# A change to a kernel

A Trainium2 kernel in raw Bass. Each change is traced through the code before it is run; then its result is given, and at the end why.

## The inputs

From the reference program:

~~~python
D_MODEL = 1024
BATCH = 1
SEQ = 256
DEPTH = 2
HEAD_DIM = 64
MOBA_HEADS = D_MODEL // (2 * HEAD_DIM)
NSA_HEADS = D_MODEL // (2 * HEAD_DIM)
NSA_KV_GROUPS = 2
NSA_HPG = NSA_HEADS // NSA_KV_GROUPS
MOBA_BLOCK = 256
MOBA_TOPK = 3
CMP_LEN = 32
CMP_STRIDE = 16
SLC_BLOCK = 64
SLC_TOPN = 16
WINDOW = 512
Q_CHUNK = 128
RMS_EPS = 1e-6
NEG = -1e9
FORCE_BONUS = 1e4
MOBA_W = MOBA_HEADS * HEAD_DIM
NSA_W = NSA_HEADS * HEAD_DIM
KV_W = NSA_KV_GROUPS * HEAD_DIM
SPLITS = [MOBA_W] * 4 + [NSA_W] + [KV_W] * 6 + [3 * NSA_HEADS] + [NSA_W]
D_IN = sum(SPLITS)
GRID_W = 64
NA_HEADS = 16
NA_HEAD_DIM = D_MODEL // NA_HEADS
NA_WIN_H = 8
NA_WIN_W = 16
MLA_HEADS = 16
MLA_Q_LORA = D_MODEL // 4
MLA_KV_LORA = D_MODEL // 8
MLA_NOPE = 64
MLA_ROPE = 32
MLA_V = 64
ROPE_THETA = 10000.0
Q_BLOCK = 128
FFN_DIM = 2816
N_EXPERTS = 8
TOP_K = 2
EXPERT_DIM = 1792
NORM_EPS = 1e-6
_drawn_inputs = setup_inputs
def setup_inputs(seed=0):
    out = dict(first_inputs(seed))
    for name, value in second_inputs(seed + 1).items():
        if name != "x":
            out[name + "_2"] = value
    return out
def setup_inputs(seed=0):
    import zlib
    import numpy as np
    out = dict(_drawn_inputs(seed))
    spreads = {}
    factors = {'pe_k': 8.0,
     'na_rpb_2': 8.0,
     'mla_q_norm_2': 8.0,
     'mla_kv_norm_2': 8.0,
     'final_norm_2': 5.639}
    for name, (base, spread) in spreads.items():
        noise = np.random.default_rng([zlib.crc32(name.encode()), seed]).standard_normal(out[name].shape)
        drawn = base * np.exp(spread * noise) if base else spread * noise
        out[name] = __import__('jax').numpy.asarray(drawn.astype(out[name].dtype))
    for name, factor in factors.items():
        out[name] = (out[name] * factor).astype(out[name].dtype)
    return out
~~~

## The kernel

This version passes the check below. Parts that the changes do not touch are left out, as marked.

~~~python
from contextlib import ExitStack
import numpy as np
import concourse.bass as bass
from concourse import mybir
F32 = mybir.dt.float32
F32R = mybir.dt.float32r
ALU = mybir.AluOpType
ACT = mybir.ActivationFunctionType
AX_X = mybir.AxisListType.X
P = 128
D = 1024
S = 256
MT = S // P
KT = D // P
HD = 64
# ... lines 16 to 31 left out
ROUNDS = NEXP + MORE
# ... lines 33 to 148 left out
COUNTS = {
# ... lines 150 to 194 left out
    "fnorm": {"rt": 1},
# ... lines 196 to 202 left out
    "hi": {"lay": 20, "na": 16, "ffn": 33, "mla": 9, "moe": 21, "more": 21},
# ... lines 204 to 210 left out
    "mean_sq": {"lay": 3, "mla": 4, "rt": 2, "end": 3},
# ... lines 212 to 215 left out
    "over": {"go": 1},
# ... lines 217 to 222 left out
    "ranked": {"go": 1},
    "raw_in0": {"pre": 1, "lay0": 5, "lay1": 4, "na": 3, "ffn": 7, "mla": 2, "moe0": 2, "moe1": 3, "moe2": 3, "moe3": 2, "moe4": 3, "moe5": 2, "moe6": 3, "moe7": 3, "more": 2},
    "raw_in1": {"pre": 1, "lay0": 5, "lay1": 4, "na": 3, "ffn": 7, "mla": 2, "moe0": 2, "moe1": 3, "moe2": 2, "moe3": 3, "moe4": 3, "moe5": 2, "moe6": 3, "moe7": 3, "more": 2},
    "raw_in2": {"pre": 1, "lay0": 5, "lay1": 4, "na": 3, "ffn": 7, "mla": 1, "moe0": 3, "moe1": 3, "moe2": 2, "moe3": 3, "moe4": 3, "moe5": 2, "moe6": 3, "moe7": 2, "more": 2},
    "raw_in3": {"pre": 1, "lay0": 5, "lay1": 4, "na": 3, "ffn": 7, "mla": 1, "moe0": 3, "moe1": 3, "moe2": 2, "moe3": 3, "moe4": 2, "moe5": 3, "moe6": 3, "moe7": 2, "more": 3},
    "raw_in4": {"pre": 1, "lay": 4, "na": 4, "ffn": 7, "mla": 1, "moe0": 3, "moe1": 2, "moe2": 3, "moe3": 3, "moe4": 2, "moe5": 3, "moe6": 3, "moe7": 2, "more": 3},
    "raw_in5": {"pre": 1, "lay": 4, "na": 4, "ffn": 6, "mla": 2, "moe0": 3, "moe1": 2, "moe2": 3, "moe3": 3, "moe4": 2, "moe5": 3, "moe6": 2, "moe7": 3, "more": 3},
    "raw_in6": {"pre": 1, "lay": 4, "na": 4, "ffn": 6, "mla": 2, "moe0": 3, "moe1": 2, "moe2": 3, "moe3": 2, "moe4": 3, "moe5": 3, "moe6": 2, "moe7": 3, "more": 3},
    "raw_in7": {"pre": 1, "lay": 4, "na": 4, "ffn": 6, "mla": 2, "moe0": 2, "moe1": 3, "moe2": 3, "moe3": 2, "moe4": 3, "moe5": 3, "moe6": 2, "moe7": 3, "more": 3},
    "raw_used": {"pre": 8, "lay0": 36, "lay1": 32, "na": 28, "ffn": 53, "mla": 13, "moe": 21, "more": 21},
    "rc": {"rt": 1},
    "rexp": {"go": 1},
    "rmax": {"go": 1},
    "router": {"mla": 1, "rt": 1},
# ... lines 237 to 239 left out
    "rp_in0": {"na": 2},
    "rp_in1": {"na": 2},
    "rp_in2": {"na": 2},
    "rp_in3": {"na": 2},
    "rstd": {"lay": 2, "mla": 2, "rt": 2, "end": 2},
    "rstd_x": {"lay": 2, "na": 2, "ffn": 2, "mla": 2},
    "rwb": {"mla": 1},
    "saved": {"rt": 2, "moe": 1, "more": 1},
    "saved_last": {"end": 1},
    "scores": {"lay": 24, "na": 16, "mla": 16},
    "sel": {"go": 2},
    "split_used": {"pre": 4, "lay": 20, "na": 16, "ffn": 33, "mla": 9, "moe": 21, "more": 21},
    "sq": {"lay": 3, "mla": 4, "rt": 2, "end": 3},
# ... lines 253 to 274 stand in the diff
    "y_row1": {"end": 1},
    "y_row2": {"end": 1},
    "y_row3": {"end": 1},
    "y_sb": {"moe": 1, "more": 1},
    "y_sb_last": {"end": 1},
# ... lines 280 to 284 left out
class Signals:
    def __init__(self, nc, ctx):
        self.nc, self.ctx, self.sems, self.made = nc, ctx, {}, {}
    def sem(self, name):
        if name not in self.sems:
            self.sems[name] = self.ctx.enter_context(self.nc.semaphore(name))
        return self.sems[name]
# ... lines 292 to 301 left out
class Count:
    def __init__(self, signals):
        self.sg = signals
# ... lines 305 to 311 left out
    def at(self, name, k, unit=1):
        v = self.sg.value(name, self.phase, self.rep, k)
        assert not isinstance(v, int) or v > 0, (name, self.phase, k, v)
        return self.sg.sem(name), v * unit
    def inc(self, name, unit=1):
        d = self.sg.made.setdefault(name, {})
        if not (isinstance(self.rep, int) and self.rep):
            d[self.phase] = d.get(self.phase, 0) + 1
        self.own[name] = self.own.get(name, 0) + 1
        return self.sg.sem(name), unit
    def last(self, name):
        return self.at(name, self.own[name])
def build(nc, dram):
    ctx = ExitStack()
    with ctx:
        at = [nc.sbuf_base + (-nc.sbuf_base) % 64]
# ... lines 328 to 337 left out
        hh = sb("h_hi", [P, KT, S], F32R)
# ... lines 339 to 346 left out
        ab = sb("ab", [P, 2, KT])
# ... lines 348 to 407 left out
        xn_f = take("xn_f", [P, MT, D])
# ... lines 409 to 413 left out
        sel = nc.alloc_sbuf_tensor_at("sel", [P, ROUNDS, MT, P], F32, offset=ya_at)
# ... lines 415 to 418 left out
        xt = take("xt", [P, D])
        xg = take("xg", [P, KT, P])
        rc = take("rc", [P, dram["rc"].shape[1]])
        row_no, before, token = rc[:, 0:S], rc[:, S:S + P], rc[:, S + P:S + P + MT]
# ... lines 423 to 432 left out
        token_of = integers("token_of", ROUNDS + 1)
# ... lines 434 to 446 left out
        PS = ctx.enter_context(nc.psum_tensor("PS", [P, 8, 512], F32))
# ... lines 448 to 481 left out
        sg = Signals(nc, ctx)
        x_rows = nc.dram_tensor("x_rows", (S, D), F32).ap()
        y_rows = nc.dram_tensor("y_rows", (1 + ROUNDS, P, D), F32).ap()
        settled = sg.sem("settled")
# ... lines 486 to 498 left out
        def na_pairs():
            out = []
            for half in range(2):
                for m in range(MT):
                    for j in range(4):
                        p = 4 * half + j
                        first = 2 * 64 if m == 0 else 0
                        out.append(dict(
# ... lines 507 to 509 left out
                            bias=[rp[:, j, a, first:first + S] for a in range(2)]))
# ... lines 511 to 547 left out
        def _(sp):
# ... lines 549 to 580 left out
            for i, (m, cols) in enumerate(((0, slice(0, D)), (1, slice(0, 512)), (1, slice(512, D)))):
                sp.wait_ge(*e.at("final", i + 1))
                sp.dma_start(dram["out"][:, m, cols], xn_f[:, m, cols]).then_inc(*e.inc("stored", 16))
            sp.wait_ge(*e.at("stored", 3, 16))
        @block.gpsimd
        def _(pool):
# ... lines 587 to 605 left out
            def rstd_halves(col, other, sums, done, name):
                pool.wait_ge(*e.at(sums, 2))
                pool.sem_inc(settled)
                mean(col, col + 1, D, name)
                pool.wait_ge(*e.at(sums, 3))
                pool.sem_inc(settled)
                g.tensor_scalar(st[:, s_ms + other:s_ms + other + 1], st[:, s_sq + other:s_sq + other + 1],
                                1.0 / D, st[:, s_ms + col:s_ms + col + 1], ALU.mult,
# ... lines 614 to 616 left out
                g.tensor_tensor(st[:, s_rs + col:s_rs + col + 1], st[:, s_ms + other:s_ms + other + 1],
# ... lines 618 to 635 left out
            pool.wait_ge(*e.at("xn", 2))
# ... lines 637 to 645 left out
            pool.wait_ge(*e.at("kr", 2))
            for a in range(2):
                r = slice((1 - a) * HD, (2 - a) * HD)
                g.tensor_copy(mk[r, :, a, :], kr[r, :].unsqueeze(1).broadcast_to([HD, 8, S])).then_inc(*e.inc("kr_set"))
# ... lines 650 to 664 stand in the diff
                for m in range(MT):
# ... lines 666 to 675 stand in the diff
            count = overfull(pool)
            for j in range(MORE):
                e.enter("more", j)
                with pool.If(count > j):
                    pool.wait_ge(*e.at("x_turned", 0))
                    g.indirect_dma_start(xt[:], None, x_rows,
                                         bass.IndirectOffsetOnAxis(ap=token_of[:, NEXP + j + 1:NEXP + j + 2], axis=0)
                                         ).then_inc(*e.inc("x_in_rows", 16))
                    pool.wait_ge(*e.at("saved", 1, 16))
# ... lines 685 to 688 left out
            for m in range(MT):
                for i, dst in enumerate((ya, yb)):
                    k = MT * i + m
                    g.indirect_dma_start(dst[:, m, :], None, every_row,
                                         bass.IndirectOffsetOnAxis(ap=row_of[:, k:k + 1], axis=0)
# ... lines 694 to 697 left out
        def _(pe):
            t = nc.tensor
            e = Count(sg)
# ... lines 701 to 712 left out
            def tok_pieces(n, banks, width, first=True, fresh=False):
                for kh in range(2):
                    w = arrived(n + kh)
                    for ks in ((0, 1), (2, 3)) if fresh else ((0, 1, 2, 3),):
                        if fresh:
                            pe.wait_ge(*e.at("h", 2 * kh + ks[-1] // 2 + 1))
                        for m in range(MT):
                            if kh == 0 and ks[0] == 0 and first:
                                bank_free(banks[m])
                            for k in ks:
                                kt = kh * 4 + k
                                lhs = [a[:, kt, m * P:(m + 1) * P] for a in (hh, hl)]
                                rhs = [a[:, k * width:(k + 1) * width] for a in w]
                                last = mm3(PS[:, banks[m], 0:width], lhs, rhs, kt == 0, kt == KT - 1)
# ... lines 727 to 754 left out
            def ada(j):
                pe.wait_ge(*e.at("raw_used", [i for i, s in enumerate(STEPS[e.phase]) if s == ("ada", j, 1)][0] + 1))
# ... lines 757 to 769 left out
            def turn(src, banks_free=4):
# ... lines 771 to 776 left out
                pe.wait_ge(*e.at("xn", 1))
                for b in range(banks_free):
                    part(b, 0)
                pe.wait_ge(*e.at("xn", 2))
# ... lines 781 to 995 left out
            def turn_tokens(k):
                pe.wait_ge(*e.at("x_in_rows", k, 16))
                for kt in range(KT):
                    last = t.transpose(PS[:, 6 + kt // 4, (kt % 4) * P:(kt % 4 + 1) * P],
                                       xt[:, kt * P:(kt + 1) * P], ident)
                last.then_inc(*e.inc("x_turned"))
            def expert(first=False):
# ... lines 1003 to 1033 left out
                for s in range(2, MOE_SLOTS):
                    up(s)
                    if s == (4 if first else 3):
                        turn_tokens(1)
                    turn_act(s - 1)
                    if first and s == 2:
                        e.resume("go")
                        pe.wait_ge(*e.at("sel", 2))
                        tokens_of(3, range(1, ROUNDS))
# ... lines 1043 to 1049 left out
            def tokens_of(bank, cols):
                for c in cols:
                    for m in range(MT):
                        last = t.matmul(PS[:, bank, 32 + c:33 + c], sel[:, c, m, :], token[:, m:m + 1],
                                        start=m == 0, stop=m == MT - 1)
                last.then_inc(*e.inc("tokens"))
            def experts():
                e.enter("go")
                pe.wait_ge(*e.at("rc", 0, 16))
                pe.wait_ge(*e.at("chosen", 0))
                ch = [rw[:, 240 + m * 8:248 + m * 8] for m in range(MT)]
                t.matmul(PS[:, 3, 0:8], before, ch[0], start=True, stop=True)
                t.matmul(PS[:, 3, 8:16], ones[:], ch[0], start=True, stop=False)
                t.matmul(PS[:, 3, 8:16], before, ch[1], start=False, stop=True).then_inc(*e.inc("ranked"))
# ... lines 1064 to 1071 stand in the diff
                    e.enter(p)
                    expert()
                count = overfull(pe)
                with pe.Fori(0, MORE) as rep:
                    e.enter("more", rep)
# ... lines 1077 to 1405 left out
        def _(act):
# ... lines 1407 to 1409 left out
            def hi_to(n):
                for i in range(done[0], min(n, SPLITS[e.phase])):
# ... lines 1412 to 1416 left out
                    a.activation(wh[:, SPL_AT[e.phase][i], :], raw[:, r, :], ACT.Copy).then_inc(*e.inc("hi"))
# ... lines 1418 to 1422 left out
            def square(xn, m, half=None):
                cols, col, name, k = slice(0, D), m, "x", m + 1 - MT
                if half is not None:
                    cols = slice(half * 512, half * 512 + 512)
                    col, name, k = (1, "x_half", 0) if half == 0 else (6, "x", 0)
                act.wait_ge(*e.at(name, k))
                a.activation(xn[:, m, cols], x[:, m, cols], ACT.Square,
                             accum_out=st[:, s_sq + col:s_sq + col + 1]).then_inc(*e.inc("sq_x"))
            def squares_end(xn):
                for i, (m, cols, col) in enumerate(((0, slice(0, D), 0), (1, slice(0, 512), 1), (1, slice(512, D), 6))):
                    act.wait_ge(*e.at("x_last", i + 1))
                    a.activation(xn[:, m, cols], x[:, m, cols], ACT.Square,
                                 accum_out=st[:, s_sq + col:s_sq + col + 1]).then_inc(*e.inc("sq"))
# ... lines 1436 to 1439 left out
            def h_hi():
                def scaled(b):
# ... lines 1442 to 1446 left out
                    for k in range(2):
                        kt = 2 * b + k
                        a.activation(hb[:, kt % 4, :], PS[:, 4 + b, k * S:(k + 1) * S], ACT.Identity,
                                     scale=ab[:, 0, kt:kt + 1], bias=ab[:, 1, kt:kt + 1]).then_inc(*e.inc("hb_act"))
                def hi(b):
                    a.activation(hh[:, 2 * b:2 * b + 2, :], hb[:, (2 * b) % 4:(2 * b) % 4 + 2, :],
                                 ACT.Copy).then_inc(*e.inc("h_hi"))
                act.wait_ge(*e.at("ab", 1))
# ... lines 1455 to 1467 left out
            def ada_out(j, buf):
                act.wait_ge(*e.at("ada_sum", PARTS[e.phase].index(j) + 1))
                j6 = j % 6
                if j6 < 4:
                    ins = a.activation(modc[:, buf, j6 * 4:j6 * 4 + 4], PS[:, 3, 0:4], ACT.Copy)
                else:
                    ins = a.activation(gate[buf][:, (j6 - 4) * 512:(j6 - 3) * 512], PS[:, 3, :], ACT.Copy)
                ins.then_inc(*e.inc("bank3"))
            def summed(n):
                act.wait_ge(*e.at("split_used", n + 2))
            def ffn():
                for s in range(FFN_SLOTS):
# ... lines 1480 to 1482 left out
                    for f in range(2):
# ... lines 1484 to 1486 left out
                        a.activation(hb[:, q % 4, :], PS[:, gbank(q), 0:S], ACT.Tanh,
                                     scale=0.5).then_inc(*e.inc("tanh"))
                    for f in range(2):
# ... lines 1490 to 1493 left out
                        a.activation(ah[:, s % 2, f, :], hb[:, q % 4, :], ACT.Copy).then_inc(*e.inc("act_hi"))
# ... lines 1495 to 1502 left out
            def x_f():
                act.wait_ge(*e.at("x_turned", 1))
                if e.phase != "go":
                    act.wait_ge(*e.at("x_lo", 0))
                for kt in range(KT):
                    ins = a.activation(xg[:, kt, :], PS[:, 6 + kt // 4, (kt % 4) * P:(kt % 4 + 1) * P], ACT.Identity,
                                       scale=ab[:, 0, kt:kt + 1], bias=ab[:, 1, kt:kt + 1])
                    if kt % 4 == 3:
                        ins.then_inc(*e.inc("x_f"))
            def x_hi():
                for i in range(2):
                    act.wait_ge(*e.at("x_f", i + 1))
                    a.activation(hh[:, 4 * i:4 * i + 4, 0:P], xg[:, 4 * i:4 * i + 4, :],
                                 ACT.Copy).then_inc(*e.inc("x_hi"))
            def keep_rows(block, name="y_sb"):
                for c in range(2):
                    ins = a.activation(ysb[:, c * 512:(c + 1) * 512], PS[:, 4 + c, :], ACT.Copy)
                ins.then_inc(*e.inc(name))
                act.wait_ge(*e.last(name))
                return act.dma_start(y_rows[block], ysb[:])
            def expert(block):
                def act_hi(s):
                    act.wait_ge(*e.at("act_turned", s + 1))
                    a.activation(eh[:, s % 4, :, :], PS[:, 2, 0:S].rearrange("p (k s) -> p k s", k=2),
                                 ACT.Copy).then_inc(*e.inc("act_hi"))
                hi_to(2)
                act.wait_ge(*e.at("split_used", 0))
                keep_rows(block).then_inc(*e.inc("saved", 16))
                for s in range(MOE_SLOTS):
# ... lines 1532 to 1534 left out
                    a.activation(hb[:, s % 2, :], PS[:, s % 2, 0:S], ACT.Tanh, scale=0.5).then_inc(*e.inc("tanh"))
# ... lines 1536 to 1538 left out
                    if s == (5 if e.phase == "moe0" else 4):
                        x_f()
                act.wait_ge(*e.at("saved", 1, 16))
                x_hi()
                hi_to(SPLITS[e.phase])
                act_hi(MOE_SLOTS - 1)
            def experts():
# ... lines 1546 to 1553 stand in the diff
                    e.enter(p)
                    done[0] = 0
                    expert(1 + i)
                act.wait_ge(*e.at("rows_set", 0, 16))
                act.wait_ge(*e.at("over", 0))
                count = overfull(act)
                with act.Fori(0, MORE) as rep:
                    e.enter("more", rep)
# ... lines 1562 to 1567 left out
                for m in range(MT):
                    act.wait_ge(*e.at("row_w", 1))
                    act.wait_ge(*e.at(f"y_row{m}", 1, 16))
                    a.activation(ya[:, m, :], ya[:, m, :], ACT.Copy,
                                 scale=rows[:, 80 + m:81 + m]).then_inc(*e.inc("ya"))
# ... lines 1573 to 1577 left out
            a.activation(cs[:], c2, ACT.Tanh, scale=0.5).then_inc(*e.inc("cs_tanh"))
# ... lines 1579 to 1596 left out
            def layer(l):
# ... lines 1598 to 1605 left out
                def scaled_q(s, dst, table):
                    act.wait_ge(*e.at("lc_in", 0, 16))
                    for f in range(4):
                        b = LAY_BANK[2 * s + f // 2]
                        ins = a.activation(dst[:, f, :], PS[:, b, (f % 2) * S:(f % 2 + 1) * S], ACT.Identity,
                                           scale=table[:, f:f + 1])
                        if f % 2 == 1:
                            ins.then_inc(*e.inc(f"bank{b}"))
                def out_rows(s, dst):
                    for m in range(MT):
                        b = LAY_BANK[2 * s + m]
                        a.activation(dst[:, m, :], PS[:, b, 0:dst.shape[2]], ACT.Copy).then_inc(*e.inc(f"bank{b}"))
                def slot(s):
                    summed(2 * s)
                    if s == 0:
# ... lines 1621 to 1623 left out
                        for g in range(2):
                            r = slice(g * HD, (g + 1) * HD)
                            ins = a.activation(kswz[r, :, g, :], PS[r, b, :].rearrange("p (w s) -> p w s", w=2), ACT.Copy)
                        ins.then_inc(*e.inc(f"bank{b}"))
# ... lines 1628 to 1633 left out
                    if s == 5:
                        for i in range(2):
                            b = LAY_BANK[2 * s + i]
                            for g in range(2):
                                r = slice(g * HD, (g + 1) * HD)
                                ins = a.activation(kmz[r, 2 * i:2 * i + 2, g, :],
                                                   PS[r, b, :].rearrange("p (k s) -> p k s", k=2), ACT.Copy)
                            ins.then_inc(*e.inc(f"bank{b}"))
                    if s == 6:
                        out_rows(s, vm)
                    if s in (3, 7):
# ... lines 1645 to 1647 left out
                        for m in range(MT):
                            a.activation(z[:, m, :], PS[:, LAY_BANK[2 * s + m], :], ACT.Tanh,
                                         scale=0.5).then_inc(*e.inc("z_tanh"))
# ... lines 1651 to 1659 left out
                def hi_part(n, half, m, bank):
                    act.wait_ge(*e.at("turned", 4 + n))
                    act.wait_ge(*e.at("split_used", 16))
                    a.activation(hh[:, 4 * half:4 * half + 4, m * P:(m + 1) * P],
                                 PS[:, bank, :].rearrange("p (k s) -> p k s", k=4), ACT.Copy).then_inc(*e.inc("h_hi"))
                def copy_pt(i):
# ... lines 1666 to 1669 left out
                    a.activation(ptp[:, i % 2, 0:n], PS[:, PS_PT, 0:n], ACT.Copy).then_inc(*e.inc("pt"))
# ... lines 1671 to 1681 left out
                a.activation(gl, gl, ACT.Tanh, scale=0.5).then_inc(*e.inc("g_tanh"))
# ... lines 1683 to 1687 left out
                for i in range(LAY_TICKS):
                    if i == 1:
                        act.wait_ge(*e.at("cmp_u", 1))
                        a.activation(cw[:, 64:96], cw[:, 0:32], ACT.Tanh,
                                     scale=0.7978845608028654).then_inc(*e.inc("cmp_tanh"))
                    if i == 2:
                        act.wait_ge(*e.at("cmp2", 1))
                        for g in range(2):
                            r, c = slice(g * HD, (g + 1) * HD), 128 + g * T_CMP
                            a.activation(cw[r, c:c + T_CMP], PS[r, 3, 0:T_CMP], ACT.Copy,
                                         scale=0.5).then_inc(*e.inc("cmp_kv"))
                        a.activation(cw[0:T_CMP, 160:288], PS[0:T_CMP, 3, 64:64 + P], ACT.Copy,
                                     scale=0.5).then_inc(*e.inc("cmp_kv"))
                    if i == 4:
                        act.wait_ge(*e.at("clogits", 1))
                        e8 = ce[:].rearrange("p m (h t) -> p (m h) t", t=16)[:, :, 0:T_CMP]
                        a.activation(e8, e8, ACT.Exp, scale=-1.0).then_inc(*e.inc("cexp"))
# ... lines 1705 to 1725 left out
                following, xn = (("lay1", xn_l), ("na", xn_n))[l]
                start(following)
                e.resume(f"lay{l}")
                for c, col in enumerate((3, 7)):
                    act.wait_ge(*e.at("split_used", 19 + c))
                    a.activation(xn_l[:, 1, c * 512:(c + 1) * 512], PS[:, PS_OUT[1] + c, :], ACT.Square,
                                 accum_out=st[:, s_sq + col:s_sq + col + 1]).then_inc(*e.inc("sq"))
# ... lines 1733 to 1738 left out
            def neighbourhood():
# ... lines 1740 to 1745 left out
                def slot(s):
                    summed(2 * s)
                    if s in (1, 3):
                        for i in range(2):
                            b = LAY_BANK[2 * s + i]
                            p = 2 * (s - 1) + 2 * i
                            a.activation(naq[:, p:p + 2, :], PS[:, b, :].rearrange("p (k s) -> p k s", k=2),
                                         ACT.Copy, scale=QS).then_inc(*e.inc(f"bank{b}"))
                    elif s in (2, 4):
                        act.wait_ge(*e.at("zeros_na", s // 2))
                        for i in range(2):
                            b = LAY_BANK[2 * s + i]
                            p = 2 * (s - 2) + 2 * i
                            for g in range(2):
                                r = slice(g * HD, (g + 1) * HD)
                                ins = a.activation(nakz[r, p:p + 2, g, :],
                                                   PS[r, b, :].rearrange("p (k s) -> p k s", k=2), ACT.Copy)
                            ins.then_inc(*e.inc(f"bank{b}"))
                    else:
                        c = 0 if s == 0 else 512
                        for m in range(MT):
                            b = LAY_BANK[2 * s + m]
                            a.activation(nav[:, m, c:c + 512], PS[:, b, :], ACT.Copy).then_inc(*e.inc(f"bank{b}"))
# ... lines 1769 to 1776 left out
                def copy_pt(i):
# ... lines 1778 to 1780 left out
                    a.activation(ptn[:, i % 2, :], PS[:, PS_PT, :], ACT.Copy).then_inc(*e.inc("pt"))
                def hi_part(n, half, m, bank):
                    act.wait_ge(*e.at("turned", 4 + n))
                    act.wait_ge(*e.at("split_used", 12))
                    a.activation(hh[:, 4 * half:4 * half + 4, m * P:(m + 1) * P],
                                 PS[:, bank, :].rearrange("p (k s) -> p k s", k=4), ACT.Copy).then_inc(*e.inc("h_hi"))
# ... lines 1787 to 1822 left out
            def latent():
# ... lines 1824 to 1826 left out
                for r in range(MORE):
                    act.dma_start(y_rows[1 + NEXP + r].rearrange("p (a b) -> p a b", b=P),
                                  ones[:].unsqueeze(1).broadcast_to([P, KT, P])).then_inc(*e.inc("rows_set", 16))
# ... lines 1830 to 1839 left out
                for m in range(MT):
                    cols = (slice(None), slice(0, 3), slice(m * P, (m + 1) * P))
                    act.wait_ge(*e.at("c_f", m + 1))
                    a.activation(hh[cols], hb[cols], ACT.Copy).then_inc(*e.inc("c_hi"))
                hi_to(5)
                def keys(half, banks):
                    act.wait_ge(*e.at("k_sum", half + 1))
                    for i, b in enumerate(banks):
                        p = 4 * half + 2 * i
                        for g in range(2):
                            r = slice(g * HD, (g + 1) * HD)
                            ins = a.activation(mk[r, p:p + 2, g, :], PS[r, b, :].rearrange("p (k s) -> p k s", k=2),
                                               ACT.Copy)
                        ins.then_inc(*e.inc(f"bank{b}"))
                def rows(half, banks):
                    for m, b in enumerate(banks):
                        a.activation(mv[:, m, half * 512:(half + 1) * 512], PS[:, b, :],
                                     ACT.Copy).then_inc(*e.inc(f"bank{b}"))
                def exp(i):
# ... lines 1859 to 1862 left out
                    for k in range(2):
                        c = u["group"] * 8 + 2 * (u["pair"] % 4) + k
                        a.activation(lgp[:, i % 3, k * S:(k + 1) * S], PS[:, PS_S[i % 2], k * S:(k + 1) * S], ACT.Exp,
                                     bias=mn(c), scale=-1.0, accum_out=sm(c)).then_inc(*e.inc("probs"))
                def copy_pt(i):
# ... lines 1868 to 1870 left out
                    a.activation(ptm[:, i % 2, :], PS[:, PS_PT, :], ACT.Copy).then_inc(*e.inc("pt"))
                def hi_part(n, half, m, bank):
                    act.wait_ge(*e.at("turned", 4 + n))
                    act.wait_ge(*e.at("split_used", 5))
                    a.activation(hh[:, 4 * half:4 * half + 4, m * P:(m + 1) * P],
                                 PS[:, bank, :].rearrange("p (k s) -> p k s", k=4), ACT.Copy).then_inc(*e.inc("h_hi"))
# ... lines 1877 to 1904 left out
            def routing():
                e.enter("rt")
                def square(m):
                    act.wait_ge(*e.at("x", m + 1 - MT))
                    a.activation(xn_f[:, m, :], x[:, m, :], ACT.Square,
                                 accum_out=st[:, s_sq + m:s_sq + m + 1]).then_inc(*e.inc("sq"))
                def take_turned(m, half):
                    a.activation(x_t[m][:, 4 * half:4 * half + 4, :],
                                 PS[:, 4 + 2 * m + half, :].rearrange("p (k t) -> p k t", k=4),
                                 ACT.Copy).then_inc(*e.inc("x_t_sb"))
                def normed(m):
                    act.wait_ge(*e.at("rstd", m + 1))
                    a.activation(xn_f[:, m, :], x[:, m, :], ACT.Copy,
                                 scale=st[:, s_rs + m:s_rs + m + 1]).then_inc(*e.inc("xn"))
                    act.wait_ge(*e.last("xn"))
                    act.dma_start(x_rows[m * P:(m + 1) * P, :], xn_f[:, m, :]).then_inc(*e.inc("saved", 16))
                square(0)
                act.dma_start(fnorm[:], dram["fnorm"]).then_inc(*e.inc("fnorm", 16))
                act.dma_start(rc[:], dram["rc"]).then_inc(*e.inc("rc", 16))
                e.enter("moe0")
                done[0] = 0
                hi_to(1)
                e.resume("mla")
# ... lines 1928 to 1930 left out
                e.resume("rt")
# ... lines 1932 to 1934 left out
                e.resume("rt")
# ... lines 1936 to 1945 left out
            squares_end(xn_f)
        @block.vector
        def _(dve):
            v = nc.vector
            e = Count(sg)
            done = [0]
            def link(ins):
                name = "dve" if e.phase != "end" else "dve_end"
                ins.then_inc(*e.inc(name))
                dve.wait_ge(*e.last(name))
            def raw_to(n):
                ph = e.phase
                for i in range(done[0], min(n, len(STEPS[ph]))):
# ... lines 1959 to 1965 left out
                    elif step[0] == "ada":
# ... lines 1967 to 1974 left out
                        for k in range(4):
                            kt = kh * 4 + k
                            w = raw[:, r, k * 512:(k + 1) * 512]
                            if kt == 0:
                                ins = v.tensor_scalar(dst, w, c[:, kt:kt + 1], None, ALU.mult)
                            else:
                                ins = v.scalar_tensor_tensor(out=dst, in0=w, scalar=c[:, kt:kt + 1], in1=dst,
# ... lines 1982 to 1984 left out
                            else:
                                ins.then_inc(*e.inc("raw_used"))
# ... lines 1987 to 1995 left out
            def normed(xn, m):
                dve.wait_ge(*e.at("rstd_x", m + 1))
                v.tensor_scalar(xn[:, m, :], x[:, m, :], st[:, s_rs + m:s_rs + m + 1], None,
                                ALU.mult).then_inc(*e.inc("xn"))
                dve.wait_ge(*e.last("xn"))
# ... lines 2001 to 2007 left out
            def norm(xn, wa, wb):
                if e.phase != "lay0":
                    normed(xn, 1)
                def lo(b):
                    dve.wait_ge(*e.at("h_hi", b + 1))
                    v.tensor_tensor(hl[:, 2 * b:2 * b + 2, :], hb[:, (2 * b) % 4:(2 * b) % 4 + 2, :],
                                    hh[:, 2 * b:2 * b + 2, :].bitcast(F32), ALU.subtract).then_inc(*e.inc("h"))
                    dve.wait_ge(*e.last("h"))
                def scaled(b):
                    dve.wait_ge(*e.at("turned", b + 1))
                    for k in range(2):
                        kt = 2 * b + k
                        ins = v.tensor_scalar(hb[:, kt % 4, :], PS[:, 4 + b, k * S:(k + 1) * S],
# ... lines 2021 to 2023 left out
                    ins.then_inc(*e.inc("hb"))
# ... lines 2025 to 2031 left out
            def make_ab(buf, bcol, gpre=None):
# ... lines 2033 to 2037 left out
                else:
                    link(v.tensor_scalar(ab[:, 0, :], modc[:, buf, 8:16], 1.0, None, ALU.add))
                v.tensor_copy(ab[:, 1, :], modc[:, buf, 0:8]).then_inc(*e.inc("ab"))
                dve.wait_ge(*e.last("ab"))
# ... lines 2042 to 2077 left out
            def x_lo():
                for i in range(2):
                    dve.wait_ge(*e.at("x_hi", i + 1))
                    v.tensor_tensor(hl[:, 4 * i:4 * i + 4, 0:P], xg[:, 4 * i:4 * i + 4, :],
                                    hh[:, 4 * i:4 * i + 4, 0:P].bitcast(F32),
                                    ALU.subtract).then_inc(*e.inc("x_lo"))
                    dve.wait_ge(*e.last("x_lo"))
            def select(c, positions, rnd):
                for m in range(MT):
                    ins = v.tensor_scalar(sel[:, c, m, :], row_no[:, rnd * P:(rnd + 1) * P],
                                          positions[:, m:m + 1], None, ALU.is_equal)
# ... lines 2089 to 2095 stand in the diff
            def weights():
                e.resume("go")
                dve.wait_ge(*e.at("rexp", 1))
                e.resume("moe0")
                link(v.tensor_tensor(rw[:, 0:16], rw[:, 0:16], rw[:, 240:256], ALU.mult))
# ... lines 2101 to 2130 left out
            def experts():
                e.enter("go")
                link(v.memset(token_of[:], 0))
                dve.wait_ge(*e.at("ranked", 1))
                both = rank[:].rearrange("p m x -> p (m x)")
                link(v.scalar_tensor_tensor(out=both, in0=PS[:, 3, 0:16], scalar=1.0, in1=chosen,
# ... lines 2137 to 2145 stand in the diff
                full, ahead, pairs, hit = rw[:, 256:264], rw[:, 264:272], rw[:, 64:128], rw[:, 272:280]
                found = rw[:, 280:281 + MORE]
                mine = rw[:, 128:144].rearrange("p (m x) -> p m x", m=MT)
                dve.wait_ge(*e.at("counted", 1))
                link(v.tensor_scalar(full, PS[:, 2, 0:8], P + 0.5, None, ALU.is_gt))
# ... lines 2151 to 2155 left out
                for i in range(MORE):
                    link(v.scalar_tensor_tensor(out=hit, in0=ahead, scalar=float(i), in1=full,
                                                op0=ALU.is_equal, op1=ALU.mult))
                    link(v.tensor_tensor(mine, rank[:], hit.unsqueeze(1).broadcast_to([P, MT, NEXP]), ALU.mult))
                    link(v.tensor_reduce(rank_more[:, i, :], mine, AX_X, ALU.add))
                    link(v.tensor_tensor(hit, hit, row_no[:, 0:NEXP], ALU.mult))
# ... lines 2162 to 2167 stand in the diff
                for p in EXPERTS[1:]:
                    start(p)
                    expert()
                dve.wait_ge(*e.at("over", 0))
                count = overfull(dve)
                with dve.Fori(0, MORE) as rep:
                    start("more", rep)
# ... lines 2175 to 2177 left out
            def place_rows():
# ... lines 2179 to 2198 left out
                for i, r in enumerate((first, second)):
                    link(v.tensor_tensor(pick, at_, r.unsqueeze(2).broadcast_to([P, MT, NEXP]), ALU.is_equal))
                    link(v.tensor_tensor(pick, pick, wcol[:], ALU.mult))
                    ins = v.tensor_reduce(rows[:, 80 + 2 * i:82 + 2 * i], pick, AX_X, ALU.add)
                    if i == 0:
                        link(ins)
                ins.then_inc(*e.inc("row_w"))
# ... lines 2206 to 2218 left out
            def layer(l):
# ... lines 2220 to 2248 left out
                        v.tensor_tensor_reduce(lgp[:, i % 3, k * n:(k + 1) * n], u["bias"],
                                               PS[:, PS_S[i % 2], k * n:(k + 1) * n], SLOPE[h], 3e38,
                                               ALU.add, ALU.min, mn(c)).then_inc(*e.inc("logits"))
# ... lines 2252 to 2274 left out
                def cmp_logits():
                    dve.wait_ge(*e.at("cscores", 1))
                    link(v.memset(ce[:], 0.0))
                    for g in range(2):
                        ins = v.tensor_tensor(
# ... lines 2280 to 2284 left out
                    ins.then_inc(*e.inc("vb"))
# ... lines 2286 to 2356 left out
                def lo_part(n, half, m, bank):
                    dve.wait_ge(*e.at("h_hi", 4 + n))
                    cols = (slice(None), slice(4 * half, 4 * half + 4), slice(m * P, (m + 1) * P))
                    v.tensor_tensor(hl[cols], PS[:, bank, :].rearrange("p (k s) -> p k s", k=4),
                                    hh[cols].bitcast(F32), ALU.subtract).then_inc(*e.inc("h"))
# ... lines 2362 to 2365 left out
                for g in range(2):
                    src = PS[g * HD:(g + 1) * HD, b, :].rearrange("p (w s) -> p w s", w=2)
                    link(v.tensor_copy(kk[0:HD, g:g + 4:3, :], src[:, :, 0:S:2]))
                    ins = v.tensor_copy(kk[HD:P, g:g + 4:3, :], src[:, :, 1:S:2])
                    if g == 0:
                        link(ins)
                ins.then_inc(*e.inc(f"bank{b}"))
# ... lines 2373 to 2428 left out
                following, xn = (("lay1", xn_l), ("na", xn_n))[l]
# ... lines 2430 to 2447 left out
            def neighbourhood():
# ... lines 2449 to 2460 left out
                        v.tensor_tensor_reduce(lgp[:, i % 3, k * S:(k + 1) * S], u["bias"][k],
                                               PS[:, PS_S[i % 2], k * S:(k + 1) * S], -1.0, 3e38,
                                               ALU.add, ALU.min, mn(c)).then_inc(*e.inc("logits"))
# ... lines 2464 to 2475 left out
                def lo_part(n, half, m, bank):
                    dve.wait_ge(*e.at("h_hi", 4 + n))
                    cols = (slice(None), slice(4 * half, 4 * half + 4), slice(m * P, (m + 1) * P))
                    v.tensor_tensor(hl[cols], PS[:, bank, :].rearrange("p (k s) -> p k s", k=4),
                                    hh[cols].bitcast(F32), ALU.subtract).then_inc(*e.inc("h"))
# ... lines 2481 to 2516 left out
            def latent():
# ... lines 2518 to 2581 left out
                def lo_part(n, half, m, bank):
                    dve.wait_ge(*e.at("h_hi", 4 + n))
                    cols = (slice(None), slice(4 * half, 4 * half + 4), slice(m * P, (m + 1) * P))
                    v.tensor_tensor(hl[cols], PS[:, bank, :].rearrange("p (k s) -> p k s", k=4),
                                    hh[cols].bitcast(F32), ALU.subtract).then_inc(*e.inc("h"))
# ... lines 2587 to 2702 left out
def tables():
# ... lines 2704 to 2734 left out
    col = p % 64
# ... lines 2736 to 2752 left out
def kernel(**inputs):
# ... lines 2754 to 2777 left out
    bias = [a["b_ada"][0], a["b_ada"][1]]
# ... lines 2779 to 2876 left out
~~~

## The check

Each version is built for the chip and then run in the instruction-level simulator with its race detector on. The run must end, and the outputs must be finite and agree with the reference within bounds. A version can fail by a data race, a semaphore race, a deadlock, NaN or inf, wrong values, a read of memory that it has not written, or a refusal by the build. The simulator fills memory that was never written with NaN and refuses most reads of bytes that still belong to an earlier tile.

## Change 1, to the kernel above

~~~diff
--- before.py
+++ after.py
@@ -253,22 +253,24 @@
     "sq_x": {"lay0": 2, "lay1": 3, "na": 3, "ffn": 3, "mla": 3},
     "stored": {"end": 3},
     "tanh": {"ffn": 22, "moe": 7, "more": 7},
-    "token_of": {"go": 2},
-    "tokens": {"go": 2},
+    "token_of": {"go": 1},
+    "tokens": {"go": 1},
     "turned": {"lay": 8, "na": 8, "ffn": 4, "mla": 8},
     "v_sum": {"mla": 1},
     "vb": {"lay": 1},
     "x": {"pre": 2, "lay": 2, "na": 2, "ffn": 2, "mla": 2},
-    "x_f": {"go": 2, "moe": 2, "more": 2},
+    "x_f": {"go": 1, "moe": 2, "more": 2},
+    "x_f_dve": {"go": 1},
     "x_half": {"lay": 1, "na": 1, "ffn": 1, "mla": 1},
     "x_hi": {"go": 2, "moe": 2, "more": 2},
     "x_in": {"pre": 1},
-    "x_in_rows": {"go": 1, "moe": 1, "more": 1},
+    "x_in_rows": {"moe": 1, "more": 1},
+    "x_picked": {"go": 2},
     "x_last": {"end": 3},
     "x_lo": {"go": 2, "moe": 2, "more": 2},
     "x_t": {"mla": 2, "rt": 2},
     "x_t_sb": {"mla": 2, "rt": 2},
-    "x_turned": {"go": 1, "moe": 1, "more": 1},
+    "x_turned": {"moe": 1, "more": 1},
     "xn": {"lay": 2, "na": 2, "ffn": 2, "mla": 2, "rt": 2},
     "y": {"pre": 1, "lay": 4},
     "y_row0": {"end": 1},
@@ -650,15 +652,7 @@
             e.enter("rt")
             for m in range(MT):
                 rstd(m + 1, [(m, m + 1, D)])
-            def gather_tokens(col):
-                pool.wait_ge(*e.at("token_of", 1 if col == 0 else 2))
-                if col == 0:
-                    pool.wait_ge(*e.at("saved", 0, 16))
-                g.indirect_dma_start(xt[:], None, x_rows,
-                                     bass.IndirectOffsetOnAxis(ap=token_of[:, col:col + 1], axis=0)
-                                     ).then_inc(*e.inc("x_in_rows", 16))
             e.enter("go")
-            gather_tokens(0)
             pool.wait_ge(*e.at("over", 1))
             for c in range(1, ROUNDS):
                 positions, rnd = (rank[:, :, c], 0) if c < NEXP else (rank_more[:, c - NEXP, :], 1)
@@ -666,10 +660,12 @@
                     ins = g.tensor_scalar(sel[:, c, m, :], row_no[:, rnd * P:(rnd + 1) * P],
                                           positions[:, m:m + 1], None, ALU.is_equal)
             ins.then_inc(*e.inc("sel"))
+            pool.wait_ge(*e.at("token_of", 1))
+            pool.wait_ge(*e.at("saved", 0, 16))
             for j, p in enumerate(EXPERTS):
                 e.enter(p)
-                pool.wait_ge(*e.at("x_turned", 0))
-                pool.wait_ge(sg.sem("token_of"), 2)
+                if j >= 1:
+                    pool.wait_ge(*e.at("x_turned", 0))
                 g.indirect_dma_start(xt[:], None, x_rows,
                                      bass.IndirectOffsetOnAxis(ap=token_of[:, j + 1:j + 2], axis=0)
                                      ).then_inc(*e.inc("x_in_rows", 16))
@@ -1064,8 +1060,14 @@
                 t.matmul(PS[:, 2, 0:8], ones[:], ch[0], start=True, stop=False)
                 t.matmul(PS[:, 2, 0:8], ones[:], ch[1], start=False, stop=True).then_inc(*e.inc("counted"))
                 pe.wait_ge(*e.at("sel", 1))
-                tokens_of(4, [0])
-                turn_tokens(1)
+                pe.wait_ge(*e.at("xn", 0))
+                for kt in range(KT):
+                    for m in range(MT):
+                        last = t.matmul(PS[:, 6 + kt // 4, (kt % 4) * P:(kt % 4 + 1) * P],
+                                        xn_f[:, m, kt * P:(kt + 1) * P], sel[:, 0, m, :],
+                                        start=m == 0, stop=m == MT - 1)
+                    if kt % 4 == 3:
+                        last.then_inc(*e.inc("x_picked"))
                 e.enter("moe0")
                 expert(first=True)
                 for p in EXPERTS[1:]:
@@ -1546,8 +1548,15 @@
                 e.enter("go")
                 act.wait_ge(*e.at("rmax", 1))
                 a.activation(rw[:, 0:16], rw[:, 0:16], ACT.Exp).then_inc(*e.inc("rexp"))
-                x_f()
-                x_hi()
+                act.wait_ge(*e.at("x_picked", 1))
+                for kt in range(4):
+                    ins = a.activation(xg[:, kt, :], PS[:, 6, kt * P:(kt + 1) * P], ACT.Identity,
+                                       scale=ab[:, 0, kt:kt + 1], bias=ab[:, 1, kt:kt + 1])
+                ins.then_inc(*e.inc("x_f"))
+                for i, name in enumerate(("x_f", "x_f_dve")):
+                    act.wait_ge(*e.at(name, 1))
+                    a.activation(hh[:, 4 * i:4 * i + 4, 0:P], xg[:, 4 * i:4 * i + 4, :],
+                                 ACT.Copy).then_inc(*e.inc("x_hi"))
                 e.resume("moe0")
                 expert(0)
                 for i, p in enumerate(EXPERTS[1:]):
@@ -2089,7 +2098,7 @@
                 return ins
             def other_tokens():
                 e.resume("go")
-                dve.wait_ge(*e.at("tokens", 2))
+                dve.wait_ge(*e.at("tokens", 1))
                 v.tensor_copy(token_of[:, 1:ROUNDS], PS[:, 3, 33:32 + ROUNDS]).then_inc(*e.inc("token_of"))
                 dve.wait_ge(*e.last("token_of"))
                 e.resume("moe0")
@@ -2137,9 +2146,6 @@
                                             op0=ALU.add, op1=ALU.mult))
                 link(v.tensor_scalar(both, both, -1.0, None, ALU.add))
                 select(0, rank[:, :, 0], 0).then_inc(*e.inc("sel"))
-                dve.wait_ge(*e.at("tokens", 1))
-                v.tensor_copy(token_of[:, 0:1], PS[:, 4, 32:33]).then_inc(*e.inc("token_of"))
-                dve.wait_ge(*e.last("token_of"))
                 link(v.tensor_reduce(rw[:, 16:18], r8, AX_X, ALU.max))
                 v.tensor_tensor(r8, r8, spread(16), ALU.subtract).then_inc(*e.inc("rmax"))
                 dve.wait_ge(*e.last("rmax"))
@@ -2162,6 +2168,12 @@
                     link(v.tensor_reduce(found[:, i + 1:i + 2], hit, AX_X, ALU.add))
                 v.tensor_copy(over[:], found).then_inc(*e.inc("over"))
                 dve.wait_ge(*e.last("over"))
+                dve.wait_ge(*e.at("x_picked", 2))
+                for kt in range(4, KT):
+                    ins = v.tensor_scalar(xg[:, kt, :], PS[:, 7, (kt - 4) * P:(kt - 3) * P],
+                                          ab[:, 0, kt:kt + 1], ab[:, 1, kt:kt + 1], ALU.mult, ALU.add)
+                ins.then_inc(*e.inc("x_f_dve"))
+                dve.wait_ge(*e.last("x_f_dve"))
                 x_lo()
                 e.resume("moe0")
                 expert(first=True)
~~~

### Trace

1. Hunks in order.
 - COUNTS: `token_of`, `tokens`, `x_f` drop to 1 in "go". `x_in_rows` and `x_turned` lose "go". `x_f_dve` (1) and `x_picked` (2) are new.
 - Pool: `gather_tokens(0)` leaves "go". The waits on `token_of` 1 and `saved` 0 move behind the second `sel`. moe0 drops its `x_turned` wait.
 - PE: the bank 4 token matmuls and `turn_tokens(1)` become 16 matmuls `xn_f` x `sel` into banks 6 and 7.
 - ACT: fills `xg[:, 0:4]` from bank 6, then `hh` in two parts.
 - DVE: `other_tokens` waits `tokens` 1, the bank 4 copy goes, and bank 7 goes to `xg[:, 4:8]` after `over`.

2. Counts. PE makes `tokens` once, through `tokens_of(3, range(1,ROUNDS))`. DVE makes `token_of` once. ACT makes `x_f` once in "go" and two `x_hi`. The PE loop increments `x_picked` at kt=3 and kt=7. `x_in_rows` starts in moe0, where `turn_tokens(1)` needs 16. Would `at("x_turned", 0)` in moe0 trip `v > 0`? `if j >= 1` skips it, and for j=1 the value is 1. Counts close.

3. Matmul meaning. Operands are `xn_f[:, m, kt*P:(kt+1)*P]`, [128 tokens, 128 features], and `sel[:, 0, m, :]`, [128 tokens, 128 positions]. `lhsT.T @ rhs` gives [features, positions], the layout the transpose of `xt` gave. kt=0 writes bank 6 columns 0:128, kt=3 columns 384:512, kt=7 bank 7 columns 384:512. Both operands are fp32. Does `start` of kt=1 damage kt=0? The Trainium skill's PSUM page says `first_mm` clears bits and not data, and the kt=0 group is already complete. Closed. An unfilled position gives zeros, finite; a non-chosen token has rank 0-1=-1 and matches nothing.

4. Is `xn_f` written before PE reads it? ACT writes it in `normed(m)` with `inc("xn")`, twice in "rt". PE waits `at("xn", 0)` in "go", the total of earlier phases, so both are in. `sel` c=0 is covered by `at("sel", 1)`. The `saved` DMA also only reads `xn_f`. Whether another tensor is laid over `xn_f` is in left-out lines.

5. Banks 6 and 7. `take_turned(1, half)` on ACT read them in "rt". ACT's `normed` order against it is left out, but PE's `wait_ge(chosen, 0)` needs the router result of both halves, and that result needs the turned tokens. ACT reads bank 6 only after the last bank 6 matmul, while PE writes bank 7; DVE reads bank 7 after `x_picked` 2. The banks differ, so no collision. Bank 7 is next written by moe0's `turn_tokens` at s=4; `up(s)` must have `hl`, whose `x_lo` follows `x_f_dve` on DVE. The exact wait is left out.

6. `xg` and `ab`. ACT writes `xg[:, 0:4]`, DVE writes `xg[:, 4:8]`. ACT's `x_hi` i=1 waits `x_f_dve`; DVE's `x_lo` i=0 waits `x_hi` 1, which waits `x_f`. The moe0 overwrite in `x_f()` waits `x_lo` 0, which is 2. The DVE operation has one PSUM tensor input, two [P,1] fp32 pointer scalars, and an SBUF output: legal. `ab` for ACT was reached through a DVE copy right after `sel`; it is now reached through `sel` 1, with no `ab` writer between them.

7. Deadlock? Pool needs `over`, which needs `counted`, issued before PE's `sel` 1 wait. PE's `x_picked` needs `sel` 1 (DVE) and `xn` (ACT, "rt"). DVE reaches `x_picked` 2 after `over`, and PE owes nothing to DVE's later work there. PE at s=2 waits `sel` 2, which Pool gives after `over`. `token_of` follows, then the gather, then s=4. No cycle.

8. Pool's moved waits. The old order was: Pool waits `saved` 0, gathers column 0, `x_in_rows`, PE `turn_tokens`, `x_turned`, ACT `x_f`, ACT `expert(0)`. So ACT could issue the next `saved` DMA only after Pool had passed its wait. Now Pool does
 `pool.wait_ge(*e.at("token_of", 1))`
 `pool.wait_ge(*e.at("saved", 0, 16))`
 with value 2*16=32, from `"saved": {"rt": 2, "moe": 1, ...}`. What stops ACT from issuing a third `saved` DMA first?

9. ACT after the change: `wait x_picked 1`, `x_f`, `x_hi`, `e.resume("moe0")`, `expert(0)`, `hi_to(2)`, `wait split_used 0`, `keep_rows(block).then_inc(*e.inc("saved", 16))`. `x_picked` comes from PE, which waited `sel` 1 and `xn` 0, not `saved`. `x_hi` 2 needs DVE's `x_f_dve`, which needs `over` and `x_picked`, again not `saved`. `keep_rows` itself waits only its `y_sb`. The first printed ACT wait on `saved` is `at("saved", 1, 16)`, 48, after the slots. Nothing printed waits for the two "rt" stores before the third DMA is issued.

10. Is Pool's wait ahead of that third DMA? `token_of` comes from `other_tokens`, which needs PE's `tokens` at s=2 of moe0, inside the first expert. ACT's `keep_rows` stands at that expert's start and waits for nothing from Pool's `saved` wait. So the third DMA is not ordered after Pool's wait, and it is probably issued first. The semaphore can run 0..48 from three DMAs while Pool asks for 32. The Trainium skill's DMA page warns of this: two in-flight DMAs sharing one semaphore can let early engine completions of the later one fill the count, and completion is not FIFO per issuing engine. The mixture 16 + 15 + 1 satisfies 32 with a row block of `x_rows` not landed.

11. Consequence: the wait can be met by different increments, and `keep_rows`'s increments are not ordered with it. The gather's read of `x_rows` then rests on an ambiguous wait. Could the xn stores be known complete some other way? The only printed "rt" path is `normed`, which issues the store and does not wait for it. Lines 1936-1945 are left out, and a `saved` wait there would close this; none is printed.

12. Remaining places. Pool now writes `sel` c>=1 without having waited `saved` or `token_of` 1; `over` orders it after DVE and after PE's `counted`. The rc table is reached through PE's `rc` wait, then `ranked`, DVE, `over`. PE's removed bank 4 write takes its reader with it. `keep_rows(0)` reads banks 4 and 5, last filled by earlier phases as far as printed.

13. Weighing. Arithmetic, banks, counts and progress all close on the printed lines. The fault that remains is `saved`: the removed gather was what held ACT's first `keep_rows` behind Pool's wait for 32. A semaphore race is reported at that wait, ahead of any wrong value. The remaining doubt is the left-out routing lines.

Verdict before the run: it fails with a semaphore race (chance of passing: 22 in 100).

### Result

The version failed with a semaphore race.

~~~text
SemaphoreRace: Pool (I-1258) waits for semaphore $134 saved >= 32, which can be met by Activation (I-11020) (incremented it to 16), Activation (I-11033) (incremented it to 32) and also by Activation (I-11033) (incremented it to 32), Activation (I-11052) (incremented it to 48): on hardware the wait may pass after either.
~~~

## Trying a fix

Steps 8 to 10 found it: Pool's wait for `saved` >= 32 may be met by ACT's I-11020 and I-11033 or with I-11052, the first `keep_rows` store. Before that store is issued, ACT must wait for the two "rt" stores, so its increment follows the counted ones.

~~~diff
--- before.py
+++ after.py
@@ -1558,4 +1558,5 @@
                     a.activation(hh[:, 4 * i:4 * i + 4, 0:P], xg[:, 4 * i:4 * i + 4, :],
                                  ACT.Copy).then_inc(*e.inc("x_hi"))
+                act.wait_ge(*e.at("saved", 0, 16))
                 e.resume("moe0")
                 expert(0)
~~~

In "go", `at("saved", 0, 16)` is 32, the sum of the two "rt" stores, and ACT can issue no third `saved` store before it is reached. Both waits for 32 then have one set of increments. The stores depend on nothing ACT does later, so no cycle arises, and no count changes. Later experts already wait for their own store. The remaining risk is a second fault, likely over memory or banks whose placement is left out, that this race hid. Chance of passing: 86 in 100.

The patched version passed the check.

The run confirms that a wait on ACT for both "rt" stores ends the reported race and that nothing else stops the check; the patched version was not run on a chip. It is a cure: the third store cannot be issued before the count of 32 is complete. It gives up the overlap of moe0's `expert(0)` on ACT with those stores. A wait directly ahead of the `dma_start` in moe0's `keep_rows` would hold back less.

## Why change 1 failed

An increment that a wait did not count is safe when it is ordered after the wait, or after the increments that the wait counted. The message and the Trainium skill's DMA page give the ground: DMAs in flight on one semaphore can fill each other's count. Before the change the first order held, through `x_in_rows` and `x_turned`; the patch supplies the second. On a chip the gather could read rows of `x_rows` that have not landed; not run.

The trace in hindsight. The forecast was right, and by the real cause. Step 8 decided it by asking what the removed gather had held back; steps 9 and 10 hold too. Step 4 (overlay of `xn_f`), step 5 (the exact bank 7 wait) and step 11 (a possible `saved` wait in the routing code) rested on left-out lines. The message settles step 11's doubt. The patched version's pass settles the overlay and bank 7 doubts for the simulator only, since those lines are unchanged in it. The trace named no second fault.

To carry over. When a change removes a gather or another step that chained one engine to another, list the semaphores on which the later wait shares increments. Check that no later DMA on the same semaphore can be issued before the wait has passed or before the DMAs that it counts have completed; otherwise order the later DMA after that wait or after the completion of the earlier group, or give the earlier group its own semaphore.
